# A change to a kernel

A Trainium2 kernel in raw Bass. Each change is traced through the code before it is run; then its result is given, and at the end why.

## The inputs

From the reference program:

~~~python
D_MODEL = 1024
BATCH = 1
SEQ = 256
DEPTH = 2
N_MIXERS = 4
RMS_EPS = 1e-6
LN_EPS = 1e-5
MLA_HEADS = 16
MLA_Q_RANK = 384
MLA_KV_RANK = 256
MLA_NOPE = 64
MLA_ROPE = 32
MLA_V = 64
ROPE_BASE = 10000.0
Q_BLOCK = 128
LRU_WIDTH = D_MODEL
LRU_HEADS = 8
LRU_HEAD_DIM = LRU_WIDTH // LRU_HEADS
CONV_WIDTH = 4
LRU_C = 8.0
POOL_WINDOWS = (2, 4, 8, 16)
POOL_GROUP = D_MODEL // len(POOL_WINDOWS)
GMLP_WIDTH = D_MODEL
GMLP_GROUPS = 4
GMLP_GROUP_DIM = GMLP_WIDTH // GMLP_GROUPS
GMLP_CHUNK = 128
D_FF = 3584
N_EXPERTS = 8
TOP_K = 2
MOE_BLOCK = 256
kernel_name = "hybrid_interleaved_mla_rglru_pool_gmlp_moe"
~~~

The reference program's inputs, by name, type and shape:

~~~text
x: float32 [1, 256, 1024]
positions: int32 [1, 256]
norm_mix: float32 [2, 1024]
norm_ffn: float32 [2, 1024]
norm_final: float32 [1024]
mla_w_in: float32 [1, 1024, 672]
mla_q_norm: float32 [1, 384]
mla_kv_norm: float32 [1, 256]
mla_w_uq: float32 [1, 384, 1536]
mla_w_ukv: float32 [1, 256, 2048]
mla_w_o: float32 [1, 1024, 1024]
lru_w_in: float32 [1, 1024, 2048]
lru_conv_w: float32 [1, 4, 1024]
lru_conv_b: float32 [1, 1024]
lru_w_a: float32 [1, 8, 128, 128]
lru_b_a: float32 [1, 1024]
lru_w_x: float32 [1, 8, 128, 128]
lru_b_x: float32 [1, 1024]
lru_lam: float32 [1, 1024]
lru_w_out: float32 [1, 1024, 1024]
pool_w_grp: float32 [0, 4, 256, 256]
pool_scale: float32 [0, 1024]
gmlp_w_in: float32 [0, 1024, 2048]
gmlp_ln_g: float32 [0, 1024]
gmlp_ln_b: float32 [0, 1024]
gmlp_w_s: float32 [0, 4, 128, 128]
gmlp_b_s: float32 [0, 4, 128]
gmlp_w_out: float32 [0, 1024, 1024]
ffn_w_gate: float32 [1, 1024, 3584]
ffn_w_up: float32 [1, 1024, 3584]
ffn_w_down: float32 [1, 3584, 1024]
moe_w_router: float32 [1, 1024, 8]
moe_w_gate: float32 [1, 8, 1024, 3584]
moe_w_up: float32 [1, 8, 1024, 3584]
moe_w_down: float32 [1, 8, 3584, 1024]
~~~

## The kernel

This version passes the check below. Parts that the changes do not touch are left out, as marked.

~~~python
from contextlib import ExitStack
import numpy as np
import concourse.bass as bass
from concourse import mybir
F32 = mybir.dt.float32
F32R = mybir.dt.float32r
BF16 = mybir.dt.bfloat16
I32 = mybir.dt.int32
ALU = mybir.AluOpType
ACT = mybir.ActivationFunctionType
AX = mybir.AxisListType.X
P = 128
# ... lines 13 to 16 left out
def trunk(nc, x, positions, norm_mix, norm_ffn, norm_final, mla_w_in, mla_q_norm, mla_kv_norm,
# ... lines 18 to 20 left out
    T, D = x.shape[1], x.shape[2]
    TT, KT = T // P, D // P
# ... lines 23 to 25 left out
    HALF = ROPE // 2
    HEADS, V = 16, 64
    NOPE = V
    QK = NOPE + ROPE
    SCALE = float(QK) ** -0.5
    F = ffn_w_gate.shape[2]
    E = moe_w_router.shape[2]
    STEPS = F // BANK
    BLOCKS = 3
    SLOT_TOKENS = 32 * BLOCKS
    SLOTS = 6
    RING = 16
    UNIT = 2048
    CONV = lru_conv_w.shape[1]
    assert T == 256 and D == 1024 and F % BANK == 0 and LAT == 672
    with ExitStack() as ctx:
        def sb(stack, name, shape, dt):
            return stack.enter_context(nc.sbuf_tensor(name, shape, dt))
        def sem(name):
            return ctx.enter_context(nc.semaphore(name))
        raw = sb(ctx, "raw", [P, SLOTS, UNIT], F32)
        res = sb(ctx, "res", [P, TT, D], F32)
        ident = sb(ctx, "ident", [P, P], F32)
        pos_col = sb(ctx, "pos_col", [P, TT], F32)
        par = sb(ctx, "par", [P, 72], F32)
        inv_freq = sb(ctx, "inv_freq", [P, HALF], F32)
        ang = sb(ctx, "ang", [P, TT, HALF], F32)
        trig = sb(ctx, "trig", [P, 2, TT, HALF], F32)
        sumsq = sb(ctx, "sumsq", [P, 4], F32)
        rstd = sb(ctx, "rstd", [P, 4], F32)
        half = sb(ctx, "half", [P, 1], F32)
        zeros = sb(ctx, "zeros", [P, P], BF16)
        n_pass_i = sb(ctx, "n_pass_i", [1, 1], I32)
        psum = ctx.enter_context(nc.psum_tensor("psum", [P, 8, BANK], F32))
        with ExitStack() as s:
            early = sb(s, "early", [P, 3, UNIT], F32)
        with ExitStack() as split:
            w_hi = sb(split, "w_hi", [P, SLOTS, UNIT], F32R)
            w_lo = sb(split, "w_lo", [P, SLOTS, UNIT], F32R)
            with ExitStack() as s:
                gain_mla = sb(s, "gain_mla", [P, D], F32)
                xn_mla = sb(s, "xn_mla", [P, TT, D], F32)
                xTh_mla = sb(s, "xTh_mla", [P, KT, T], F32R)
                xTl_mla = sb(s, "xTl_mla", [P, KT, T], F32R)
                q = sb(s, "q", [P, TT, HEADS, QK], F32)
                k = sb(s, "k", [P, TT, HEADS, QK], F32)
                mask = sb(s, "mask", [P, 2 * P], F32)
            with ExitStack() as s:
                gain_ffn = sb(s, "gain_ffn", [P, D], F32)
                xn_ffn = sb(s, "xn_ffn", [P, TT, D], F32)
                xTh_ffn = sb(s, "xTh_ffn", [P, KT, T], F32R)
                xTl_ffn = sb(s, "xTl_ffn", [P, KT, T], F32R)
                hid_f = sb(s, "hid_f", [P, TT, BANK], F32)
                hTh_f = sb(s, "hTh_f", [P, TT, 4, P], F32R)
                hTl_f = sb(s, "hTl_f", [P, TT, 4, P], F32R)
            with ExitStack() as s:
                gain_lru = sb(s, "gain_lru", [P, 2 * D], F32)
                xn_lru = sb(s, "xn_lru", [P, TT, D], F32)
                xTh_lru = sb(s, "xTh_lru", [P, KT, T], F32R)
                xTl_lru = sb(s, "xTl_lru", [P, KT, T], F32R)
                gate_br = sb(s, "gate_br", [P, KT, T], F32)
                x_br = sb(s, "x_br", [P, KT, CONV - 1 + T], F32)
                with ExitStack() as s2:
                    a_sq = sb(s2, "a_sq", [P, KT // 2, T], F32)
                xch = sb(s, "xch", [P, 2, T], F32R)
                xcl = sb(s, "xcl", [P, 2, T], F32R)
                sp_t = sb(s, "sp_t", [P, 8, KT], F32)
        with ExitStack() as s:
            raw_more = sb(s, "raw_more", [P, 2 * SLOTS, UNIT], F32)
            xn_moe = sb(s, "xn_moe", [P, TT, D], F32)
            with ExitStack() as s2:
                xT_moe = sb(s2, "xT_moe", [P, KT, T], F32)
            xn_out = sb(s, "xn_out", [P, TT, D], F32)
            gain_moe = sb(s, "gain_moe", [P, D], F32)
            gain_out = sb(s, "gain_out", [P, D], F32)
            y_main = sb(s, "y_main", [SLOT_TOKENS, D], F32)
            y_sum = sb(s, "y_sum", [SLOT_TOKENS, D], F32)
            xg = sb(s, "xg", [P, KT, SLOT_TOKENS], F32)
            hT = sb(s, "hT", [P, 4, 4, SLOT_TOKENS], F32)
            onehot = sb(s, "onehot", [P, TT, SLOT_TOKENS], F32)
            onehot_T = sb(s, "onehot_T", [SLOT_TOKENS, T], F32)
            before = sb(s, "before", [P, P], F32)
            ones = sb(s, "ones", [P, P], F32)
            slot_no = sb(s, "slot_no", [P, SLOT_TOKENS], F32)
            wr = sb(s, "wr", [P, KT, E], F32)
            wr_gain = sb(s, "wr_gain", [P, KT, E], F32)
            rt = sb(s, "rt", [P, 8, TT, E], F32)
            rs = sb(s, "rs", [P, 8, TT], F32)
            key = sb(s, "key", [P, TT, E], F32)
            last_gate = sb(s, "last_gate", [P, TT], F32)
            half_sq = sb(s, "half_sq", [P, 2 * TT], F32)
            row_base = sb(s, "row_base", [P, TT, E], F32)
            row_of = sb(s, "row_of", [P, 2, TT], I32)
            lower = sb(s, "lower", [P, E, E], F32)
            beats = sb(s, "beats", [P, 2, E, E], F32)
            spare_row = sb(s, "spare_row", [P, 1], F32)
            hid = sb(s, "hid", [SLOT_TOKENS, 2 * BANK], F32)
            xg_odd = sb(s, "xg_odd", [P, KT, SLOT_TOKENS], F32)
        NO_ROW = E * SLOT_TOKENS
        LAST_ROWS = (E - 1) * SLOT_TOKENS
        x_rows = nc.dram_tensor("x_rows", (NO_ROW + P, D), F32, kind="Internal").ap()
        y_rows = nc.dram_tensor("y_rows", (NO_ROW + P, D), F32, kind="Internal").ap()
        ROW_STEPS, ROWS_KNOWN = 21, 15
        picked = raw_more[:, 1:3].rearrange("p a (b d) -> p (a b) d", d=D)
        x_slots = picked[0:SLOT_TOKENS, 0]
        gathered = (xg, xg_odd)
        latent = res[:, :, 0:LAT]
        c_hi, c_lo = xTh_mla, xTl_mla
        probs_T = early[:, 0, 0:12 * P].rearrange("p (b n) -> p b n", b=4)
        xT_in = early[:, 2].rearrange("p (k t) -> p k t", t=T)
        k_row = k[:, 1].rearrange("p h c -> p (h c)")
        gain_col, x_sumsq, x_rstd = k_row[:, 0:KT], k_row[:, 8:8 + TT], k_row[:, 12:12 + TT]
        rope_scratch = [gain_mla[:, n * 256:(n + 1) * 256].rearrange("p (h c) -> p h c", c=HALF) for n in range(3)]
        gain_rows = q[0:KT, 0].rearrange("p h c -> p (h c)")[:, 2 * P:3 * P]
        rows = k[:, 0].rearrange("p h c -> p (h c)")[:, 0:P]
        angle_area = q[:, 1].rearrange("p h c -> p (h c)")
        pos_area = q[0:TT, 0].rearrange("p h c -> p (h c)")
        pos_f, pos_i = pos_area[:, 0:P], pos_area[:, P:2 * P].bitcast(I32)
        turns = angle_area[:, 0:2 * TT * HALF].rearrange("p (n t c) -> p n t c", n=2, t=TT)
        red = angle_area[:, P:P + 2 * TT * HALF].rearrange("p (n t c) -> p n t c", n=2, t=TT)
        rope_area = res[:, 1, LAT:LAT + HEADS * HALF].rearrange("p (h c) -> p h c", c=HALF)
        qkT = gain_mla.rearrange("p (b n) -> p b n", b=2)
        v = xn_mla
        res_row = res.rearrange("p t c -> p (t c)")
        probs = res_row[:, 0:12 * P].rearrange("p (b n) -> p b n", b=4)
        att = res_row[:, 12 * P:13 * P].rearrange("p (a b) -> p a b", b=32)
# ... lines 152 to 157 stand in the diff
        states = xn_lru.rearrange("p a (c t) -> p (a c) t", t=T)
        landed = [sem(f"landed{n}") for n in range(SLOTS)]
        hi_done = [sem(f"hi_done{n}") for n in range(SLOTS)]
        lo_done = [sem(f"lo_done{n}") for n in range(SLOTS)]
        used = [sem(f"used{n}") for n in range(SLOTS)]
        FFN_BASE = 2
        LRU_BASE = FFN_BASE + STEPS
        MOE_BASE = [LRU_BASE + (13 - s + SLOTS - 1) // SLOTS for s in range(SLOTS)]
        SPLIT_USES = [LRU_BASE + (9 - s + SLOTS - 1) // SLOTS for s in range(SLOTS)]
        def mla_use(n):
            return n % SLOTS, n // SLOTS + 1
        def lru_use(n):
            return n % SLOTS, LRU_BASE + n // SLOTS + 1
        x_in = [sem(f"x_in{t}") for t in range(TT)]
        x_again = sem("x_again")
        gain_lat = sem("gain_lat")
        wx_landed = sem("wx_landed")
        pass_over = sem("pass_over")
        var_ready = sem("var_ready")
        rstd_ready = sem("rstd_ready")
        mult_in = sem("mult_in")
        mult_ready = sem("mult_ready")
        small_in = sem("small_in")
        gain_in = [sem(f"gain_in{n}") for n in range(4)]
        const = sem("const")
        moe_const = sem("moe_const")
        link_s = sem("link_s")
        xn_ready = sem("xn_ready")
        xT_ps = sem("xT_ps")
        xT_hi = sem("xT_hi")
        xT_lo = sem("xT_lo")
        rows_ps = sem("rows_ps")
        cols_ready = sem("cols_ready")
        angles = sem("angles")
        trig_ready = sem("trig_ready")
        lat_ps = sem("lat_ps")
        lat_ready = sem("lat_ready")
        c_ready = sem("c_ready")
        c_ps = sem("c_ps")
        c_hi_s = sem("c_hi_s")
        c_lo_s = sem("c_lo_s")
        q_ps = sem("q_ps")
        q_copied = sem("q_copied")
        kv_ps = sem("kv_ps")
        kv_copied_a = sem("kv_copied_a")
        kv_copied_v = sem("kv_copied_v")
        pool_link = sem("pool_link")
        qk_ready = sem("qk_ready")
        qkT_ps = sem("qkT_ps")
        qkT_ready = sem("qkT_ready")
        score_ps = sem("score_ps")
        max_ready = sem("max_ready")
        exp_ready = sem("exp_ready")
        probs_ready = sem("probs_ready")
        probsT_ps = sem("probsT_ps")
        probsT_ready = sem("probsT_ready")
        o_ps = sem("o_ps")
        o_hi = sem("o_hi")
        o_lo = sem("o_lo")
        heads_over = sem("heads_over")
        proj_ps = sem("proj_ps")
        fg_ps = sem("fg_ps")
        fu_ps = sem("fu_ps")
        fd_ps = sem("fd_ps")
        f_tanh = sem("f_tanh")
# ... lines 223 to 228 stand in the diff
        sp_exp = sem("sp_exp")
        sp_in = sem("sp_in")
        xbr_ps = sem("xbr_ps")
        xbr_copied = sem("xbr_copied")
        gate_ps = sem("gate_ps")
        gate_copied = sem("gate_copied")
        xc_ready = sem("xc_ready")
        xc_hi = sem("xc_hi")
        xc_lo = sem("xc_lo")
        ri_ps = sem("ri_ps")
        ri_ready = sem("ri_ready")
        tap_ready = sem("tap_ready")
        drive_ready = sem("drive_ready")
        a_ready = sem("a_ready")
        state_ready = sem("state_ready")
        gelu_ready = sem("gelu_ready")
        y_ready = sem("y_ready")
        out_ps = sem("out_ps")
        moe_in = sem("moe_in")
        xT_moe_a = sem("xT_moe_a")
        xT_moe_v = sem("xT_moe_v")
        wr_ready = sem("wr_ready")
        res_ready = sem("res_ready")
        logit_ps = sem("logit_ps")
        gained = sem("gained")
        top_diff = sem("top_diff")
        top_exp = sem("top_exp")
        mask_ready = sem("mask_ready")
        rank_ps = sem("rank_ps")
        total_ps = sem("total_ps")
        plan_ready = sem("plan_ready")
        RING_PLACES = [(3, 1), (3, 2), (5, 1), (5, 2), (4, 1), (4, 2), (0, 1), (0, 2),
                       (1, 0), (2, 0), (1, 2), (2, 2), (3, 0), (4, 0), (5, 0), (0, 0)]
        assert len(RING_PLACES) == RING
        m_landed = [sem(f"m_landed{n}") if part else landed[s] for n, (s, part) in enumerate(RING_PLACES)]
        freed = sem("freed")
        onehot_ready = sem("onehot_ready")
        xg_ps = sem("xg_ps")
        xg_a = sem("xg_a")
        xg_v = sem("xg_v")
        m_tanh = sem("m_tanh")
        m_mid = sem("m_mid")
        m_hid = sem("m_hid")
        hT_ready = sem("hT_ready")
        ohT_ready = sem("ohT_ready")
        main_ps = sem("main_ps")
        x_moved = sem("x_moved")
        x_landed = sem("x_landed")
        main_ready = sem("main_ready")
        side_ps = sem("side_ps")
        y_ready_m = sem("y_ready_m")
        comb_ps = sem("comb_ps")
# ... lines 281 to 349 left out
        def transpose_tokens(pe, phase, src, tiles=range(2)):
            for t in tiles:
                if phase < 2:
                    pe.wait_ge(xn_ready, TT * (phase - 1) + t + 1)
                for h in range(2):
                    if phase == 2:
                        pe.wait_ge(xn_ready, TT + 2 * t + h + 1)
                    for a in range(4):
                        kt = 4 * h + a
                        mm = pe.transpose(psum[:, 2 * t + h, a * P:(a + 1) * P],
                                          src[:, t, kt * P:(kt + 1) * P], ident[:])
# ... lines 361 to 441 left out
        QUARTERS = [slice(32 * n, 32 * (n + 1)) for n in range(4)]
# ... lines 443 to 510 left out
        def _(pool):
            links = [0]
            def link(ins):
                links[0] += 1
                ins.then_inc(pool_link, 1)
# ... lines 516 to 518 left out
            link(pool.memset(ident[:], 0.0))
            pool.affine_select(out=ident[:], in_=ident[:], compare_op=ALU.not_equal, fill=1.0, base=0,
# ... lines 521 to 639 left out
        def _(act):
            def copy(dst, src):
                return act.activation(dst, src, ACT.Copy)
            for n in range(W_IN, W_UQ):
                act.sem_inc(hi_done[mla_use(n)[0]], 1)
            def xT_scaled(t):
                act.wait_ge(cols_ready, 1)
                act.wait_ge(xT_ps, 2 * t + 1)
                for a in range(4):
                    ins = act.activation(xT_in[:, a, t * P:(t + 1) * P], psum[:, 2 * t, a * P:(a + 1) * P],
                                         ACT.Copy, scale=gain_col[:, a:a + 1])
                    if a % 2 == 1:
                        ins.then_inc(xT_hi, 1)
# ... lines 653 to 661 left out
            def c_high(t):
                for b, n in enumerate([4, 1]):
                    act.wait_ge(c_ps, 2 * t + b + 1)
                    copy(c_hi[:, 4 * b:4 * b + n, t * P:(t + 1) * P],
                         psum[:, b, 0:n * P].rearrange("p (a b) -> p a b", b=P)).then_inc(c_hi_s, 1)
            def q_copy(t):
                for b in range(3):
# ... lines 669 to 672 left out
                    copy(q[:, t].rearrange("p h c -> p (h c)")[:, b * BANK:(b + 1) * BANK],
# ... lines 674 to 688 left out
                q_copy(t)
            for n in range(W_O, W_O + 2):
                split_hi(act, mla_use(n))
            for t in range(TT):
                for b in (0, 1):
                    act.wait_ge(kv_ps, 4 * t + b + 1)
                    src = psum[:, KV_BANKS[t][b]].rearrange("p (h c) -> p h c", h=4)
                    copy(k[:, t, 4 * b:4 * b + 4, 0:NOPE], src[:, :, 0:NOPE]).then_inc(kv_copied_a, 1)
                    copy(v[:, t, 4 * b * V:4 * (b + 1) * V].rearrange("p (h c) -> p h c", h=4),
                         src[:, :, NOPE:NOPE + V]).then_inc(kv_copied_a, 1)
            for n in range(W_O + 2, W_O + 4):
                split_hi(act, mla_use(n))
            def qk_copy(h):
                act.wait_ge(qkT_ps, h + 1)
                copy(qkT[0:QK, h % 2, :], psum[0:QK, h % 2, :]).then_inc(qkT_ready, 1)
            def exps(h):
                act.wait_ge(max_ready, h + 1)
                b = h % 4
                for r, (c0, c1) in enumerate([(0, P), (P, 3 * P)]):
                    act.activation(probs[:, b, c0:c1], probs[:, b, c0:c1], ACT.Exp, scale=SCALE,
                                   bias=nmx[:, 2 * b + r:2 * b + r + 1],
                                   accum_out=tot[:, 2 * b + r:2 * b + r + 1]).then_inc(exp_ready, 1)
            def pT_copy(h):
                act.wait_ge(probsT_ps, h + 1)
                if h >= 4:
                    act.wait_ge(o_ps, (h - 4) // 2 + 1)
                copy(probs_T[:, h % 4, :], psum[:, 4 + h % 2, 0:3 * P]).then_inc(probsT_ready, 1)
            def o_high(g):
                act.wait_ge(o_ps, g + 1)
                copy(xTh_mla[:, g, :], psum[:, 6 + g % 2, 0:T]).then_inc(o_hi, 1)
            for i in range(HEADS + 7):
                if i < HEADS:
                    qk_copy(i)
                if 0 <= i - 4 < HEADS:
                    pT_copy(i - 4)
                if 0 <= i - 2 < HEADS:
                    exps(i - 2)
                if i >= 7 and i % 2 == 1:
                    o_high((i - 7) // 2)
            for s in (0, 1):
                split_hi(act, (s, FFN_BASE + 1))
            act.wait_ge(sp_in, 1)
            act.activation(sp_t[:, 0], sp_t[:, 1], ACT.Exp, scale=-1.0).then_inc(sp_exp, 1)
            xT_high(act, 1, xTh_ffn, [0])
            for s in (2, 3):
                split_hi(act, (s, FFN_BASE + 1))
            xT_high(act, 1, xTh_ffn, [1])
            def ffn_step(i, last=False):
                split_hi(act, (4, i + FFN_BASE + 1))
                act.wait_ge(fg_ps, i + 1)
                act.activation(hid_f[:, 0], psum[:, 0], ACT.Tanh, scale=0.5).then_inc(f_tanh, 1)
                split_hi(act, (5, i + FFN_BASE + 1))
# ... lines 741 to 748 stand in the diff
                ffn_step(i)
            ffn_step(STEPS - 1, last=True)
            def square_lru(t, b):
                act.wait_ge(res_ready, TT * t + b + 1)
                cols = slice(b * BANK, (b + 1) * BANK)
                act.activation(xn_lru[:, t, cols], res[:, t, cols], ACT.Square, scale=float(D) ** -0.5,
                               accum_out=sumsq[:, b * TT + t:b * TT + t + 1]).then_inc(squared, 1)
            s_ax = lru_use(L_AX)
            for b in range(2):
                square_lru(0, b)
            square_lru(1, 0)
            xT_high(act, 2, xTh_lru, [0], [0])
            square_lru(1, 1)
            xT_high(act, 2, xTh_lru, [0], [1])
            xT_high(act, 2, xTh_lru, [1])
            act.wait_ge(wx_landed, 16)
            split_hi(act, s_ax)
            split_hi(act, lru_use(L_G))
            def x_copy(c):
                s, n = lru_use(L_X + c // 2)
                if c % 2 == 0:
                    act.wait_ge(xbr_ps, c // 2 + 1)
                else:
                    act.wait_ge(used[s], n)
                copy(x_br[:, c, CONV - 1:], psum[:, c % 2, 0:T]).then_inc(xbr_copied, 1)
                if c == 0:
                    act.wait_ge(pads, 1)
                act.wait_ge(xbr_copied, c + 1)
                act.activation(states[:, c], x_br[:, c, 0:T], ACT.Identity, scale=par[:, c:c + 1],
                               bias=par[:, CB + c:CB + c + 1]).then_inc(tap_ready, 1)
            def xc_high(c):
                act.wait_ge(xc_ready, c + 1)
                if c > 1:
                    act.wait_ge(ri_ps, c - 1)
                copy(xch[:, c % 2], states[:, c]).then_inc(xc_hi, 1)
            def sigmoids(c):
                if c < KT - 1:
                    act.wait_ge(ri_ps, c + 1)
                else:
                    act.wait_ge(used[s_ax[0]], s_ax[1])
                for g, dst in enumerate([decay[:, c], drive[:, c]]):
                    act.activation(dst, psum[:, 2 + c % 2, g * T:(g + 1) * T], ACT.Sigmoid,
                                   bias=par[:, BA + g * KT + c:BA + g * KT + c + 1]).then_inc(ri_ready, 1)
            def tanhs(h):
                for c in range(4 * h, 4 * h + 4):
                    act.wait_ge(drive_ready, c + 1)
                    act.activation(states[:, c], decay[:, c], ACT.Tanh, scale=sp_t[:, 1, c:c + 1]).then_inc(a_ready, 1)
            def decays(h):
                for c in range(4 * h, 4 * h + 4):
                    act.activation(decay[:, c], decay[:, c], ACT.Exp, scale=sp_t[:, 7, c:c + 1]).then_inc(a_ready, 1)
            def gate_out(c, func):
# ... lines 800 to 844 left out
            def xT_copy(t):
                act.wait_ge(xT_ps, 4 * 3 + 2 * t + 1)
                copy(xT_moe[:, 0:4, t * P:(t + 1) * P],
# ... lines 848 to 866 left out
            def xg_copy_a(p):
                act.wait_ge(xg_ps, 2 * p + 1)
                copy(xg[:, 0:4, :], psum[:, BANK_T[0], 0:4 * SLOT_TOKENS].rearrange("p (a b) -> p a b", b=SLOT_TOKENS)
                     ).then_inc(xg_a, 1)
            def main_copies(n, p, items, last=False):
                for i in items:
# ... lines 873 to 877 left out
                    copy(y_main[QUARTERS[b], d * BANK:(d + 1) * BANK], psum[QUARTERS[3], MAIN_BANKS[i]]
# ... lines 879 to 903 left out
        def _(pe):
            pe.wait_ge(const, 1)
            pe.wait_ge(gain_in[0], 16)
            pe.transpose(psum[:, 7, 0:KT], gain_rows, ident[0:KT, 0:KT]).then_inc(rows_ps, 1)
            def transpose_input(t):
                pe.wait_ge(x_in[t], 16)
                for h in range(2):
                    for a in range(4):
                        mm = pe.transpose(psum[:, 2 * t + h, a * P:(a + 1) * P],
                                          res[:, t, (4 * h + a) * P:(4 * h + a + 1) * P], ident[:])
                    mm.then_inc(xT_ps, 1)
            def latent_products(t, n):
# ... lines 916 to 919 left out
                for a in range(k0, k0 + nk):
                    if a % 2 == 0:
                        pe.wait_ge(xT_hi if a < 4 else xT_lo, 2 * t + a % 4 // 2 + 1)
                    for b in range(2):
                        for rows_q in QUARTERS:
# ... lines 925 to 933 left out
            def transpose_latents(t):
# ... lines 935 to 937 left out
                for b, n in enumerate([4, 1]):
                    for a in range(n):
                        col = (4 * b + a) * P
                        mm = pe.transpose(psum[:, b, a * P:(a + 1) * P], latent[:, t, col:col + P], ident[:])
# ... lines 942 to 946 left out
            pe.transpose(psum[:, 0, 0:TT], pos_f, ident[0:TT, 0:TT]).then_inc(rows_ps, 1)
            pe.transpose(psum[:, 1, 0:72], rows[0:72, :], ident[0:72, 0:72]).then_inc(rows_ps, 1)
# ... lines 949 to 989 left out
            def transpose_qk(h):
                if h >= 2:
                    pe.wait_ge(qkT_ready, h - 1)
                for n, src in enumerate([q[:, 0, h], q[:, 1, h], k[:, 0, h], k[:, 1, h]]):
                    mm = pe.transpose(psum[0:QK, h % 2, n * P:(n + 1) * P], src, ident[:])
# ... lines 995 to 1003 left out
            def transpose_probs(h):
# ... lines 1005 to 1007 left out
                for n in range(3):
                    mm = pe.transpose(psum[:, 4 + h % 2, n * P:(n + 1) * P],
                                      probs[:, h % 4, n * P:(n + 1) * P], ident[:])
# ... lines 1011 to 1014 left out
                    pe.wait_ge(o_lo, g - 1)
                quarters = [(2 * g + n // 2, n % 2, slice(32 * n, 32 * (n + 1))) for n in range(4)]
                for h, half_v, rows_o in quarters:
                    c0 = h * V + half_v * 32
                    pe.matmul(psum[rows_o, 6 + g % 2, 0:T], v[:, 0, c0:c0 + 32], probs_T[:, h % 4, 0:T],
                              start=True, stop=False, tile_position=(0, rows_o.start))
                for h, half_v, rows_o in quarters:
                    c0 = h * V + half_v * 32
                    mm = pe.matmul(psum[rows_o, 6 + g % 2, P:T], v[:, 1, c0:c0 + 32], probs_T[:, h % 4, T:3 * P],
                                   start=False, stop=True, tile_position=(0, rows_o.start))
                mm.then_inc(o_ps, 1)
            pe.wait_ge(qk_ready, TT + 1)
            pe.wait_ge(kv_copied_a, 4 * TT)
            pe.wait_ge(kv_copied_v, 4 * TT)
            for i in range(HEADS + 5):
                if i < HEADS:
                    transpose_qk(i)
                if 0 <= i - 4 < HEADS:
                    transpose_probs(i - 4)
                if i >= 6 and i % 2 == 0:
                    values((i - 6) // 2)
                if 0 <= i - 1 < HEADS:
                    scores(i - 1)
            def out_projection(use, first, hT, lT, done):
                for t in range(TT):
                    for b in range(2):
                        terms, marks, units = [], {}, {}
                        last = t == TT - 1 and b == 1
                        for a in range(KT):
                            s = use(first + a // 2)[0]
                            if t == 0 and b == 0 and a % 2 == 0:
                                units[a] = use(first + a // 2)
                            tok, cols = slice(t * P, (t + 1) * P), slice(b * BANK, (b + 1) * BANK)
                            terms.append((hT[:, a, tok], lT[:, a, tok], unit(w_hi, s, D)[:, a % 2, cols],
                                          unit(w_lo, s, D)[:, a % 2, cols]))
                            if last and a % 2 == 1:
                                marks[a] = used[s]
                        if not last:
                            marks[KT - 1] = done
                        if last:
                            transpose_tokens(pe, 1, xn_ffn, [0])
                        product(pe, psum[:, 2 * t + b], terms, marks=marks, units=units)
            pe.wait_ge(o_lo, HEADS // 2)
            pe.wait_ge(probsT_ready, HEADS)
            out_projection(mla_use, W_O, xTh_mla, xTl_mla, proj_ps)
            pe.wait_ge(xT_lo, 6)
            for b in range(4):
                pe.matmul(psum[:, 4 + b, 0:P], zeros[:], zeros[:], start=True, stop=False, skip_group_check=True)
            def ffn_step(i, first=False, last=False):
                def half_layer(w, t, bank, marks):
                    units = {4 * h: (2 * w + h, i + FFN_BASE + 1) for h in range(2)} if t == 0 else {}
                    tok = slice(t * P, (t + 1) * P)
# ... lines 1067 to 1076 stand in the diff
                    product(pe, psum[:, 4 + 2 * t + b], [
                        (hTh_f[:, t, a], hTl_f[:, t, a],
                         unit(w_hi, 4 + a // 2, D)[:, a % 2, b * BANK:(b + 1) * BANK],
                         unit(w_lo, 4 + a // 2, D)[:, a % 2, b * BANK:(b + 1) * BANK]) for a in range(4)],
                        start=False, stop=False, marks=marks, units=units)
                half_layer(0, 0, 0, {KT - 1: fg_ps})
                if first:
                    transpose_tokens(pe, 1, xn_ffn, [1])
                half_layer(1, 0, 1, {KT - 1: fu_ps})
# ... lines 1086 to 1097 stand in the diff
                down(1, 1, {1: used[4], 3: used[5]})
            ffn_step(0, first=True)
            with pe.Fori(1, STEPS - 1) as i:
                ffn_step(i)
            ffn_step(STEPS - 1, last=True)
            transpose_tokens(pe, 2, xn_lru, [0])
            for n in range(14):
                pe.matmul(psum[:, 4, 0:P], zeros[:], zeros[:], start=True, stop=True)
            transpose_tokens(pe, 2, xn_lru, [1])
            def channels(first, c, bank, done):
                s, n = lru_use(first + c // 2)
                if c % 2 == 0:
                    ready(pe, (s, n))
                cols = slice((c % 2) * P, (c % 2 + 1) * P)
                for h in range(2):
                    if (first, c) == (L_X, 0):
                        pe.wait_ge(xT_lo, 11 + h)
                    product(pe, psum[:, bank, 0:T], [
                        (unit(w_hi, s, 256)[:, a, cols], unit(w_lo, s, 256)[:, a, cols], xTh_lru[:, a], xTl_lru[:, a])
                        for a in range(4 * h, 4 * h + 4)], start=h == 0, stop=h == 1,
                        marks={3: done if c % 2 == 0 else used[s]} if h == 1 else {})
            def gates_of(c):
                s, n = lru_use(L_AX)
                if c == 0:
                    ready(pe, (s, n))
                if c >= 2:
                    pe.wait_ge(ri_ready, 2 * c - 2)
                pe.wait_ge(xc_lo, c + 1)
                for g in range(2):
                    wg_hi = unit(w_hi, s, P)[:, g * KT + c]
                    wg_lo = unit(w_lo, s, P)[:, g * KT + c]
                    product(pe, psum[:, 2 + c % 2, g * T:(g + 1) * T],
                            [(wg_hi, wg_lo, xch[:, c % 2], xcl[:, c % 2])],
                            marks={} if g == 0 else {0: ri_ps if c < KT - 1 else used[s]})
            for i in range(2 * KT):
                if i < KT:
                    if i >= 2:
                        pe.wait_ge(xbr_copied, i - 1)
                    channels(L_X, i, i % 2, xbr_ps)
                else:
                    c = i - KT
                    if c >= 4:
                        pe.wait_ge(gate_copied, c - 3)
                    channels(L_G, c, 4 + c % 4, gate_ps)
                if 0 <= i - 3 < KT:
                    gates_of(i - 3)
            def transpose_residual(t, h):
                pe.wait_ge(res_ready, LRU_HALVES + TT * t + h + 1)
                for a in range(4):
                    mm = pe.transpose(psum[:, 2 * t + h, a * P:(a + 1) * P],
                                      res[:, t, (4 * h + a) * P:(4 * h + a + 1) * P], ident[:])
                mm.then_inc(xT_ps, 1)
            def logits(t):
                pe.wait_ge(wr_ready, 1)
                for a in range(KT):
                    if a % 4 == 0:
                        pe.wait_ge((xT_moe_a, xT_moe_v)[a // 4], t + 1)
                    for rows_q in QUARTERS:
# ... lines 1156 to 1173 left out
            for h in range(2):
                pe.wait_ge(y_ready, h + 1)
                for t in range(TT):
                    for b in range(2):
                        last = t == TT - 1 and b == 1
                        for a in range(4 * h, 4 * h + 4):
# ... lines 1180 to 1188 left out
                            for rows_q in QUARTERS:
# ... lines 1190 to 1203 left out
            def gather_rows(a, t):
                cols = slice((a % 4) * SLOT_TOKENS, (a % 4 + 1) * SLOT_TOKENS)
                for rows_q in QUARTERS:
# ... lines 1207 to 1234 left out
            def combine_last(t, d):
                for rows_q in QUARTERS:
# ... lines 1237 to 1242 left out
            def down_main(e, j, a, i, start=False, stop=False):
                b, d = ITEMS[i]
                return tile(QUARTERS[3], MAIN_BANKS[i], slice(0, BANK), hT[:, H_BUF[j], a, QUARTERS[b]],
                            down_weights(e, j, a, d), start=start, stop=stop)
            def down_side(e, j, a, d, start=False, stop=False):
                for b in range(BLOCKS):
                    mm = tile(QUARTERS[b], BANK_Y[d], slice(0, BANK), hT[:, H_BUF[j], a, QUARTERS[b]],
# ... lines 1250 to 1292 left out
            def expert(p, e):
# ... lines 1294 to 1297 left out
                for m in range(4):
                    for w in range(2):
# ... lines 1300 to 1304 left out
                        for a in range(KT):
# ... lines 1306 to 1308 left out
                            for h in range(WIDTH[m]):
                                for b in range(BLOCKS):
                                    mm = tile(QUARTERS[b], (BANK_G, BANK_U)[w][h], slice(0, BANK),
                                              gathered[e % 2][:, a, QUARTERS[b]],
# ... lines 1313 to 1350 left out
        def _(dve):
            links = [0]
            var_count = [0]
            def link(ins):
                links[0] += 1
                ins.then_inc(link_s, 1)
                dve.wait_ge(link_s, links[0])
                return ins
# ... lines 1359 to 1516 left out
                if i >= 7 and i % 2 == 1:
                    o_low((i - 7) // 2)
            dve.wait_ge(o_ps, HEADS // 2)
            dve.sem_inc(heads_over, 1)
            def add_projection(t, done, last_use):
                for b in range(2):
                    if t == TT - 1 and b == 1:
                        dve.wait_ge(used[last_use[0]], last_use[1])
                    else:
                        dve.wait_ge(done, 2 * t + b + 1)
                    r = res[:, t, b * BANK:(b + 1) * BANK]
                    link(dve.tensor_tensor(r, r, psum[:, 2 * t + b], ALU.add))
            for s in (0, 1):
                split_lo(dve, (s, FFN_BASE + 1))
            dve.scalar_tensor_tensor(out=sp_t[:, 1], in0=par[:, LAM:LAM + KT], scalar=-1.0,
                                     in1=par[:, LAM:LAM + KT], op0=ALU.mult, op1=ALU.max).then_inc(sp_in, 1)
            link(dve.tensor_scalar(sp_t[:, 2], par[:, LAM:LAM + KT], -1.0, 0.0, ALU.mult, ALU.max))
            dve.wait_ge(sp_exp, 1)
            link(dve.tensor_scalar(sp_t[:, 3], sp_t[:, 0], 2.0, None, ALU.add))
            link(dve.reciprocal(sp_t[:, 3], sp_t[:, 3]))
            link(dve.tensor_tensor(sp_t[:, 3], sp_t[:, 0], sp_t[:, 3], ALU.mult))
            link(dve.tensor_tensor(sp_t[:, 4], sp_t[:, 3], sp_t[:, 3], ALU.mult))
            link(dve.memset(sp_t[:, 5], 0.0))
            for n in range(9, 0, -1):
                link(dve.scalar_tensor_tensor(out=sp_t[:, 5], in0=sp_t[:, 5], scalar=1.0 / (2 * n + 1),
                                              in1=sp_t[:, 4], op0=ALU.add, op1=ALU.mult))
            link(dve.scalar_tensor_tensor(out=sp_t[:, 5], in0=sp_t[:, 5], scalar=1.0, in1=sp_t[:, 3],
                                          op0=ALU.add, op1=ALU.mult))
            link(dve.scalar_tensor_tensor(out=sp_t[:, 6], in0=sp_t[:, 5], scalar=2.0, in1=sp_t[:, 2],
                                          op0=ALU.mult, op1=ALU.add))
            link(dve.tensor_scalar(sp_t[:, 7], sp_t[:, 6], -8.0, None, ALU.mult))
            link(dve.tensor_scalar(sp_t[:, 1], sp_t[:, 6], 8.0, None, ALU.mult))
            dve.wait_ge(x_again, 16)
            add_projection(0, proj_ps, mla_use(W_O + 3))
            norm(0, xn_ffn, gain_ffn, gain_in[2])
            xT_low(dve, 1, xTl_ffn, xTh_ffn, [0])
            split_lo(dve, (2, FFN_BASE + 1))
            add_projection(1, proj_ps, mla_use(W_O + 3))
            norm(1, xn_ffn, gain_ffn, gain_in[2])
            split_lo(dve, (3, FFN_BASE + 1))
            xT_low(dve, 1, xTl_ffn, xTh_ffn, [1])
            def f_silu(i, t):
                dve.wait_ge(f_tanh, i * TT + (t + 1))
                dve.scalar_tensor_tensor(out=hid_f[:, t], in0=hid_f[:, t], scalar=1.0, in1=psum[:, 2 * t],
                                         op0=ALU.add, op1=ALU.mult).then_inc(f_mid, 1)
            def f_times_up(i, t):
                dve.wait_ge(f_mid, i * TT + (t + 1))
                if t == 0:
                    dve.wait_ge(fu_ps, i + 1)
                else:
                    dve.wait_ge(used[3], i + FFN_BASE + 1)
                dve.scalar_tensor_tensor(out=hid_f[:, t], in0=hid_f[:, t], scalar=0.5, in1=psum[:, 2 * t + 1],
# ... lines 1569 to 1581 stand in the diff
                f_times_up(i, 1)
                split_lo(dve, (1, i + FFN_BASE + 2))
                f_hT_low(i, 1)
            ffn_step(0, first=True)
            with dve.Fori(1, STEPS) as i:
                ffn_step(i)
            def add_ffn(t, b):
                if (t, b) == (1, 1):
                    dve.wait_ge(used[5], FFN_BASE + STEPS)
                else:
                    dve.wait_ge(fd_ps, 2 * t + b + 1)
                r = res[:, t, b * BANK:(b + 1) * BANK]
                dve.tensor_tensor(r, r, psum[:, 4 + 2 * t + b], ALU.add).then_inc(res_ready, 1)
                dve.wait_ge(res_ready, TT * t + b + 1)
            def variance_lru(t):
                dve.wait_ge(squared, TT * t + 2)
                var_count[0] += 1
                dve.tensor_scalar(rstd[:, t:t + 1], sumsq[:, t:t + 1], sumsq[:, TT + t:TT + t + 1], RMS_EPS,
                                  ALU.add, ALU.add).then_inc(var_ready, 1)
            def normed_lru(t):
                dve.wait_ge(gain_in[3], 16)
                dve.wait_ge(rstd_ready, var_count[0])
                for b in range(2):
                    cols = slice(b * BANK, (b + 1) * BANK)
                    dve.scalar_tensor_tensor(out=xn_lru[:, t, cols], in0=res[:, t, cols], scalar=rstd[:, t:t + 1],
                                             in1=gain_lru[:, cols], op0=ALU.mult, op1=ALU.mult).then_inc(xn_ready, 1)
            add_ffn(0, 0)
            add_ffn(0, 1)
            variance_lru(0)
            normed_lru(0)
            add_ffn(1, 0)
            add_ffn(1, 1)
            xT_low(dve, 2, xTl_lru, xTh_lru, [0], [0])
            variance_lru(1)
            xT_low(dve, 2, xTl_lru, xTh_lru, [0], [1])
            normed_lru(1)
            xT_low(dve, 2, xTl_lru, xTh_lru, [1])
            def conv(c):
                dve.wait_ge(tap_ready, c + 1)
                for w in range(1, CONV):
                    ins = dve.scalar_tensor_tensor(out=states[:, c], in0=x_br[:, c, w:w + T],
                                                   scalar=par[:, w * KT + c:w * KT + c + 1], in1=states[:, c],
                                                   op0=ALU.mult, op1=ALU.add)
                    if w < CONV - 1:
                        link(ins)
                ins.then_inc(xc_ready, 1)
            def xc_low(c):
                dve.wait_ge(xc_hi, c + 1)
                dve.tensor_tensor(xcl[:, c % 2], states[:, c], xch[:, c % 2].bitcast(F32),
                                  ALU.subtract).then_inc(xc_lo, 1)
            def driven(c):
                dve.wait_ge(ri_ready, 2 * c + 2)
# ... lines 1634 to 1759 left out
            def transpose_tokens_of(p, e, to_xg):
                dve.wait_ge(x_landed, p * 16 * (E - 1) + e * 16)
                return [dve.transpose(to_xg[QUARTERS[to], :, QUARTERS[b]],
                                      x_slots[QUARTERS[b]].rearrange("p (a b) -> p a b", b=P)[:, :, QUARTERS[to]])
                        for to in range(4) for b in range(BLOCKS)][-1]
# ... lines 1765 to 1775 left out
            def transpose_hidden(n, m, h):
                j = FIRST_BANK[m] + h
                dve.wait_ge(m_hid, n * STEPS + (j + 1))
                for to in range(4):
                    for b in range(BLOCKS):
                        ins = dve.transpose(
                            hT[QUARTERS[to], H_BUF[j], :, QUARTERS[b]].rearrange("p (h r) s -> p h r s", r=2),
                            hid[QUARTERS[b], h * BANK:(h + 1) * BANK].rearrange("s (h p r) -> s h r p", h=2, r=2
                                                                               )[:, :, :, QUARTERS[to]])
                ins.then_inc(hT_ready, 1)
            def transpose_onehot(p):
                dve.wait_ge(onehot_ready, p * 4 + 4)
                for t_from in range(4):
                    for b in range(BLOCKS):
                        ins = dve.transpose(
                            onehot_T[QUARTERS[b]].rearrange("p (t c) -> p t c", c=P)[:, :, QUARTERS[t_from]],
                            onehot[QUARTERS[t_from], :, QUARTERS[b]])
                ins.then_inc(ohT_ready, 1)
            steps = [0]
            def then(ins, p):
                steps[0] += 1
                ins.then_inc(rows_ready, 1)
# ... lines 1798 to 1923 left out
~~~

## The check

Each version is built for the chip and then run in the instruction-level simulator with its race detector on. The run must end, and the outputs must be finite and agree with the reference within bounds. A version can fail by a data race, a semaphore race, a deadlock, NaN or inf, wrong values, a read of memory that it has not written, or a refusal by the build. The simulator fills memory that was never written with NaN and refuses most reads of bytes that still belong to an earlier tile.

## Change 1, to the kernel above

~~~diff
--- before.py
+++ after.py
@@ -152,6 +152,7 @@
         mx, nmx, tot, inv = att[:, 0], att[:, 1], att[:, 2], att[:, 3]
         Q_BANKS = [(4, 5, 2), (6, 7, 3)]
         KV_BANKS = [(0, 1, 4, 5), (2, 6, 7, 3)]
+        hT_f = xn_ffn[:, 0, 0:4 * P].rearrange("p (a b) -> p a b", b=P)
         decay = gain_lru.rearrange("p (c t) -> p c t", t=T)
         drive = x_br[:, :, CONV - 1:]
         CB, BA, LAM, MOE_GAIN = 32, 40, 56, 64
@@ -223,6 +224,7 @@
         f_mid = sem("f_mid")
         f_hid = sem("f_hid")
         fT_ps = sem("fT_ps")
+        fT_v = sem("fT_v")
         fT_hi = sem("fT_hi")
         fT_lo = sem("fT_lo")
         pads = sem("pads")
@@ -741,8 +743,12 @@
                 act.wait_ge(used[1], i + FFN_BASE + 1)
                 act.activation(hid_f[:, 1], psum[:, 2], ACT.Tanh, scale=0.5).then_inc(f_tanh, 1)
                 for t in range(TT):
-                    act.wait_ge(fT_ps, i * TT + t + 1)
-                    copy(hTh_f[:, t], psum[:, 2 * t].rearrange("p (a b) -> p a b", b=P)).then_inc(fT_hi, 1)
+                    if t == 0:
+                        act.wait_ge(fT_v, i + 1)
+                        copy(hTh_f[:, 0], hT_f[:]).then_inc(fT_hi, 1)
+                    else:
+                        act.wait_ge(fT_ps, i + 1)
+                        copy(hTh_f[:, 1], psum[:, 2].rearrange("p (a b) -> p a b", b=P)).then_inc(fT_hi, 1)
                     for s in ((2 * t, 2 * t + 1) if not last else (0, 1, 2, 3) if t == 0 else ()):
                         split_hi(act, (s, i + FFN_BASE + 2))
             with act.Fori(0, STEPS - 1) as i:
@@ -1067,10 +1073,10 @@
                     product(pe, psum[:, bank], [
                         (xTh_ffn[:, a, tok], xTl_ffn[:, a, tok], unit(w_hi, 2 * w + a // 4, BANK)[:, a % 4],
                          unit(w_lo, 2 * w + a // 4, BANK)[:, a % 4]) for a in range(KT)], marks=marks, units=units)
-                def transpose_hidden(t):
-                    pe.wait_ge(f_hid, i * TT + (t + 1))
+                def transpose_second():
+                    pe.wait_ge(f_hid, i * TT + TT)
                     for a in range(4):
-                        mm = pe.transpose(psum[:, 2 * t, a * P:(a + 1) * P], hid_f[:, t, a * P:(a + 1) * P], ident[:])
+                        mm = pe.transpose(psum[:, 2, a * P:(a + 1) * P], hid_f[:, 1, a * P:(a + 1) * P], ident[:])
                     mm.then_inc(fT_ps, 1)
                 def down(t, b, marks):
                     units = {2 * h: (4 + h, i + FFN_BASE + 1) for h in range(2)} if t == 0 and b == 0 else {}
@@ -1086,12 +1092,11 @@
                 if first:
                     pe.wait_ge(xT_lo, 8)
                 half_layer(0, 1, 2, {3: used[0], 7: used[1]})
-                transpose_hidden(0)
                 half_layer(1, 1, 3, {3: used[2], 7: used[3]})
                 pe.wait_ge(fT_lo, i * TT + 1)
                 over = {3: fd_ps} if last else {}
                 down(0, 0, over)
-                transpose_hidden(1)
+                transpose_second()
                 down(0, 1, over)
                 pe.wait_ge(fT_lo, i * TT + 2)
                 down(1, 0, over)
@@ -1569,13 +1574,21 @@
                                          op0=ALU.mult, op1=ALU.mult).then_inc(f_hid, 1)
             def f_hT_low(i, t):
                 dve.wait_ge(fT_hi, i * TT + (t + 1))
-                dve.tensor_tensor(hTl_f[:, t], psum[:, 2 * t].rearrange("p (a b) -> p a b", b=P),
+                dve.tensor_tensor(hTl_f[:, t], hT_f[:] if t == 0 else psum[:, 2].rearrange("p (a b) -> p a b", b=P),
                                   hTh_f[:, t].bitcast(F32), ALU.subtract).then_inc(fT_lo, 1)
+            def f_transpose_first(i):
+                dve.wait_ge(f_hid, i * TT + 1)
+                for to in range(4):
+                    for b in range(4):
+                        ins = dve.transpose(hT_f[QUARTERS[to], :, QUARTERS[b]], hid_f[QUARTERS[b], 0].rearrange(
+                            "p (a b) -> p a b", b=P)[:, :, QUARTERS[to]])
+                ins.then_inc(fT_v, 1)
             def ffn_step(i, first=False):
                 for s in (4,) if first else (2, 3, 4):
                     split_lo(dve, (s, i + FFN_BASE + 1))
                 f_silu(i, 0)
                 f_times_up(i, 0)
+                f_transpose_first(i)
                 f_silu(i, 1)
                 f_hT_low(i, 0)
                 split_lo(dve, (0, i + FFN_BASE + 2))
~~~

### Trace

**Step 1, the hunks in order.**
- Hunk 1 adds the view `hT_f` over `xn_ffn[:, 0, 0:512]`, shape [128, 4, 128], F32.
- Hunk 2 adds the semaphore `fT_v`.
- Hunk 3 (ACT): the t = 0 copy into `hTh_f[:, 0]` reads `hT_f` after `fT_v >= i + 1`. The t = 1 copy reads bank 2 after `fT_ps >= i + 1`.
- Hunk 4 (PE): `transpose_hidden(t)` becomes `transpose_second()`, for bank 2 only, with the wait `f_hid >= 2i + 2`.
- Hunk 5 (PE): `transpose_hidden(0)` and its wait on `f_hid >= 2i + 1` are gone.
- Hunk 6 (DVE): 16 block transposes from `hid_f[:, 0]` into `hT_f`, then `fT_v` + 1. `f_hT_low(i, 0)` reads `hT_f` instead of bank 0.

**Step 2, whose bytes `hT_f` occupies.** Offsets from the base of the three inner stacks, per partition: `gain_ffn` 0 to 4096, `xn_ffn` 4096 to 12288, so `hT_f` is 4096 to 6144. `xTh_ffn` starts at 12288 and `hid_f` at 28672.

In the LRU stack `gain_lru` is 0 to 8192 and `xn_lru` 8192 to 16384. `hT_f` therefore lies in the second half of `gain_lru`. Does the gain load hit it during the FFN? The load is in a left-out line. The printed reader uses `gain_lru[:, cols]` with cols below 1024, which is bytes 0 to 4096, so only that half has to be loaded. The printed use of the upper half is `decay[:, 4]` and `decay[:, 5]`, written by `sigmoids`, long after the FFN. `xn_moe` also covers the bytes, later still. `square_lru` writes from 8192 on, clear of the view.

**Step 3, earlier contents.** `norm(0, xn_ffn, ...)` wrote `xn_ffn[:, 0]`, and PE read it in `transpose_tokens(pe, 1, xn_ffn, [0])`. The first write to `hT_f` follows `f_times_up(0, 0)`, which waits `fu_ps >= 1`. PE raises that after those transposes, and the Trainium skill's TensorE page says matmuls complete in program order. Inside the loop, `transpose_tokens(pe, 1, xn_ffn, [1])` reads only the second tile, at 8192 on. `v` shares the bytes too, but its last readers precede `heads_over`.

**Step 4, the transpose index by index.** Input: `hid_f[QUARTERS[b], 0]`, viewed [32, 4, 128], cut to columns `QUARTERS[to]`: [32, 4, 32], tokens 32b on, channels a*128 + 32*to on. Output: `hT_f[QUARTERS[to], :, QUARTERS[b]]`, also [32, 4, 32]: partition = channel within a, column = token. For b = 1, to = 2, a = 3: token 40, channel 384 + 70 goes to partition 70, block 3, column 40.

That matches the PE form, which put block a at columns a*128 with tokens along the free dimension. All 16 (to, b) pairs cover 128 x 128 for each a, so no byte of `hT_f` stays old. The skill's VectorE page gives DVE 32x32 blocks only, and each instruction here is a row of four such blocks. There is one input each, so the two-quadrant hang cannot arise. In `f_hT_low` both SBUF inputs start at partition 0.

**Step 5, DVE read after write.** The page warns that the drain does not protect a same-engine read. `f_transpose_first` waits `f_hid >= 2i + 1`: 1 at i = 0, 2i + 1 in the middle, 2*STEPS - 1 at the last trip; exactly what `f_times_up(i, 0)` raises. Reading `hT_f` back in `f_hT_low(i, 0)` waits `fT_hi >= 2i + 1`, which ACT raises after `fT_v >= i + 1`. Only the last of 16 transposes increments. DVE is a strict FIFO engine by the skill, and the blocks are equal in size, so the last increment stands for all.

**Step 6, semaphore counts.** `fT_v`: one increment per trip, wait i + 1; STEPS = 7 gives 1 to 7. `fT_ps`: formerly two per trip, now one, wait i + 1. `fT_hi`: still two, raised by ACT in order t = 0, t = 1. `fT_lo`: two as before. `f_hid`: PE waits 2i + 2, reached by `f_times_up(i, 1)`. No count is short. Each new wait has its incrementing instructions on one engine. The printed lists give fewer semaphores than the 256 on the core, of which some are reserved; those in left-out lines cannot be counted.

**Step 7, what the removed PE wait guarded.** Bank 0 is rewritten by `half_layer(0, 0, 0)` of trip i + 1. Its readers are the ACT tanh and `f_silu(i, 0)`. PE still waits `fT_lo >= 2i + 1`, raised on DVE behind `f_mid` and `f_hid`, hence after both readers. Bank 1's reader `f_times_up(i, 0)` is behind the same wait. Bank 2 before `transpose_second`: tanh and silu of t = 1 precede `f_hid` 2i + 2. Bank 2 in trip i + 1: PE has waited `fT_lo >= 2i + 2`, after both the ACT copy and the subtract. No same-bank collision appears.

**Step 8, overwrites in the next trip.** Could ACT overwrite `hTh_f[:, 0]` while PE is in `down(0, 1)` of trip i? ACT now waits `fT_v >= i + 2`, whose DVE chain includes `fu_ps >= i + 2`, raised by PE after all downs of trip i. The same chain protects `hTl_f[:, 0]`.

`hid_f[:, 0]`: the tanh of trip i + 1 follows ACT's own wait on `fT_v >= i + 1`, so the DVE transposes have read it. `hT_f`: trip i + 1's transposes follow `fT_hi >= 2i + 1` for ACT's read. For DVE's read, `fT_lo` to PE to `fg_ps` to `f_tanh` closes it. `hTh_f[:, 1]` is held by `fT_ps`, which PE raises after the previous `down(1, ...)`.

**Step 9, circular waits.** DVE: silu 0 (tanh 0), times-up 0 (`fu_ps`), transposes, silu 1 (tanh 1), `f_hT_low(i, 0)` (ACT copy 0). ACT: tanh 0, split 5, `used[1]`, tanh 1, `fT_v`, copy 0, splits 0 and 1, `fT_ps`. PE reaches `used[1]` and `used[3]` needing nothing new, then `fT_lo`, `down(0, 0)`, then `f_hid >= 2i + 2`.

DVE gets there through `split_lo` of slot 0, which needs ACT's split after copy 0, already released by `fT_v`, and `used[3]`, issued before `down(0, 0)`. No cycle closes. In the last trip ACT splits slots 0 to 3 after copy 0, and `used[2]` and `used[3]` precede the downs. The low split of slot 5 is in left-out lines and is untouched.

**Step 10, operands.** `QUARTERS` is defined outside the engine bodies. ACT copies F32 SBUF to F32R SBUF, and the subtract takes the same values, so high plus low still rebuilds the hidden value. No SBUF is added.

**Step 11, weighing.** No fault was found. The riskiest access is the DVE write into bytes shared with `gain_lru`. It is closed by `in1=gain_lru[:, cols]`, which needs only the lower half, with the unseen load line as the remaining doubt. The forecast is that the version passes.

Verdict before the run: it passes the check (chance of passing: 88 in 100).

### Result

The version passed the check. It also gave the right result on a Trainium2 chip.

## Why change 1 passed

A near version read memory that it had not written, or went out of bounds:

~~~text
RuntimeError: Attempt to read data for sbuf tensor hT_f (id: 36) accessed memory that's potentially conflicting with
  - x_br (line 43, 
~~~

From that version to this one:

~~~diff
--- before.py
+++ after.py
@@ -79,5 +79,4 @@
                 hTh_f = sb(s, "hTh_f", [P, TT, 4, P], F32R)
                 hTl_f = sb(s, "hTl_f", [P, TT, 4, P], F32R)
-                hT_f = sb(s, "hT_f", [P, 4, P], F32)
             with ExitStack() as s:
                 gain_lru = sb(s, "gain_lru", [P, 2 * D], F32)
@@ -154,4 +153,5 @@
         Q_BANKS = [(4, 5, 2), (6, 7, 3)]
         KV_BANKS = [(0, 1, 4, 5), (2, 6, 7, 3)]
+        hT_f = xn_ffn[:, 0, 0:4 * P].rearrange("p (a b) -> p a b", b=P)
         decay = gain_lru.rearrange("p (c t) -> p c t", t=T)
         drive = x_br[:, :, CONV - 1:]
~~~

The riskiest choice is where the new buffer lives, because the FFN and LRU stacks share addresses and LRU tensors may be filled before the FFN ends. From the base of those stacks, in bytes per partition, `hTl_f` ends at 4096 + 8192 + 8192 + 8192 + 4096 + 4096 + 4096 = 40960. `x_br` starts at 8192 + 8192 + 8192 + 8192 + 8192 = 40960. The FFN tensors therefore stop exactly where `x_br` begins.

The near version added `hT_f = sb(s, "hT_f", [P, 4, P], F32)` there, at 40960 to 43008, inside `x_br`. The message names that pair. The early writer is likely the padding of the columns before `x_br[:, c, CONV - 1:]`, signalled by `pads`, but its lines are left out.

This version uses `hT_f = xn_ffn[:, 0, 0:4 * P].rearrange(...)`, at 4096 to 6144. Its first write follows `dve.wait_ge(fu_ps, i + 1)`, and PE raises `fu_ps` after it has transposed `xn_ffn` tile 0. In the LRU stack those bytes lie in the upper half of `gain_lru`, whose printed use is `decay`, after the FFN.

The deciding rule is the check's own statement, confirmed by the message: most reads of bytes that still belong to another tile are refused. The shapes in the code place the two tensors.

The trace in hindsight. The forecast was right. Step 2, placing `hT_f` by bytes against the LRU stack, decided it, with step 3 on earlier contents. Two statements are false. Step 3 puts `transpose_tokens(pe, 1, xn_ffn, [1])` "Inside the loop"; it runs only under `if first:`, in `ffn_step(0, first=True)` before the `Fori`, and it still reads only the second tile. Step 2 says "The printed use of the upper half is `decay[:, 4]` and `decay[:, 5]`"; the upper half of `gain_lru` holds `decay[:, 4]` to `decay[:, 7]`, and only 4 and 5 lie under the view. Both conclusions stand. Steps 2 and 11 rested on the left-out gain load, and the pass settles for the simulated run that it does not disturb `hT_f`. Step 6 took STEPS as 7 with `BANK` not printed, and step 9 left the low split of slot 5 unseen; the run ended, so no deadlock arose there. The trace did not note that the old FFN tensors end exactly at `x_br`.

To carry over. When a change adds a scratch buffer in a stack that shares addresses with a later phase, add up both stacks in bytes and look for later-phase tensors that are written early, such as padding; a view over a dead tensor needs the same check plus its last reader.
